# A change to a kernel

A Trainium2 kernel in Tile. Each change is traced through the code before it is run; then its result is given, and at the end why.

## The inputs

From the reference program:

~~~python
D_MODEL = 1024
BATCH = 1
SEQ = 512
DEPTH = 1
SSD_INNER = 2 * D_MODEL
SSD_HEAD_DIM = 64
SSD_HEADS = SSD_INNER // SSD_HEAD_DIM
SSD_GROUPS = 8
SSD_HEADS_PER_GROUP = SSD_HEADS // SSD_GROUPS
SSD_STATE = 128
SSD_CONV = 4
SSD_CHUNK = 128
SSD_CONV_DIM = SSD_INNER + 2 * SSD_GROUPS * SSD_STATE
SC_WIDTH = D_MODEL
SC_KERNEL = 3
N_EXPERTS = 64
TOP_K = 8
N_EXPERT_GROUPS = 8
TOPK_EXPERT_GROUPS = 4
D_EXPERT = 256
ROUTED_SCALE = 2.5
MOE_BLOCK = 128
LN_EPS = 1e-5
RMS_EPS = 1e-5
ALPHA = (2.0 * DEPTH) ** 0.25
BETA = (8.0 * DEPTH) ** -0.25
_IN_SIZES = (SSD_INNER, SSD_CONV_DIM, SSD_HEADS, SC_WIDTH, SC_WIDTH, SC_WIDTH, D_MODEL, D_MODEL)
IN_COLS = int(sum(_IN_SIZES))
IN_SPLITS = [int(v) for v in np.cumsum(_IN_SIZES)[:-1]]
kernel_name = "hybrid_ssd_shortconv_moe_block"
~~~

The reference program's inputs, by name, type and shape:

~~~text
x: float32 [1, 512, 1024]
c: float32 [1, 1024]
w_ada: float32 [1, 1024, 6144]
b_ada: float32 [1, 6144]
w_in: float32 [1, 1024, 11296]
ssd_conv_w: float32 [1, 4, 4096]
ssd_conv_b: float32 [1, 4096]
ssd_dt_bias: float32 [1, 32]
ssd_A_log: float32 [1, 32]
ssd_D: float32 [1, 32]
ssd_norm_w: float32 [1, 2048]
w_ssd_out: float32 [1, 2048, 1024]
sc_conv_w: float32 [1, 3, 1024]
w_sc_out: float32 [1, 1024, 1024]
w_o: float32 [1, 1024, 1024]
ln1_g: float32 [1, 1024]
ln1_b: float32 [1, 1024]
router_w: float32 [1, 1024, 64]
router_bias: float32 [1, 64]
w_gate: float32 [1, 64, 1024, 256]
w_up: float32 [1, 64, 1024, 256]
w_down: float32 [1, 64, 256, 1024]
sh_gate: float32 [1, 1024, 256]
sh_up: float32 [1, 1024, 256]
sh_down: float32 [1, 256, 1024]
ln2_g: float32 [1, 1024]
ln2_b: float32 [1, 1024]
~~~

## The kernel

This version passes the check below. Parts that the changes do not touch are left out, as marked.

~~~python
from contextlib import ExitStack
from itertools import chain, islice
import concourse.bass as bass
import concourse.tile as tile
from concourse import mybir
from concourse._compat import with_exitstack
F32 = mybir.dt.float32
FR = mybir.dt.float32r
BF = mybir.dt.bfloat16
I32 = mybir.dt.int32
AF = mybir.ActivationFunctionType
OP = mybir.AluOpType
AX = mybir.AxisListType
PSUM = bass.MemoryType.PSUM
DRAM = bass.MemoryType.DRAM
T, D, P = 512, 1024, 128
KD = D // P
NT = T // P
NH, G, NS, HP = 32, 8, 128, 4
E, FE = 64, 256
ALPHA = 2.0 ** 0.25
EPS = 1e-5
NPAGE = 14
NPAGB = 7
NST = 4
CAPS = ((1, 320), (4, 192), (3, 160), (4, 128), (15, 96), (13, 64), (20, 32), (NST, 128))
GRP = 2
XA = 3
NXG = 3
HOFF, LOFF = 0.5, 0.5
NH0 = 0
def LORD(n):
    return range(n - 1, -1, -1)
AHEAD = 14
NDEF = 2
FORD = "q0 q1 q2 q3 r0 r1 r2 r3 s0 s1 s2 s3"
NADA = 3
BEY = 100
ENG3 = ("PP", "VP", "VV", "VV")
NWK = 5
AD = "VVVV"
NCV = 4
SCP = 0
PSPLIT = ()
C_Z, C_X, C_B, C_C, C_DT = 0, 2048, 4096, 5120, 6144
C_SB, C_SC, C_SH, C_GA, C_GB = 6176, 7200, 8224, 9248, 10272
NCOL = 11296
@with_exitstack
def block_kernel(ctx: ExitStack, tc: tile.TileContext, a, out, dbg=None):
    nc = tc.nc
    dbg = dbg or {}
    V, S, PE, GP, SY = nc.vector, nc.scalar, nc.tensor, nc.gpsimd, nc.sync
    def dump(name, ap):
        if name in dbg:
            SY.dma_start(dbg[name], ap)
    const = ctx.enter_context(tc.tile_pool(name="const", bufs=1))
    pa = ctx.enter_context(tc.tile_pool(name="pages", bufs=NPAGE))
    hold = ctx.enter_context(tc.tile_pool(name="hold", bufs=1))
    hm = [hold.tile([P, 1024], FR, name="hm%d" % i, tag="hm", bufs=8) for i in range(8)]
    res = [hold.tile([P, 1024], F32, name="res%d" % i) for i in range(4)]
    wset = [tuple(hold.tile([P, 1024], FR, name="w%s%d" % (q, i)) for q in "hl") for i in range(3)]
    wring = list(wset)
    wkp = ctx.enter_context(tc.tile_pool(name="wk", bufs=NWK))
    dram = ctx.enter_context(tc.tile_pool(name="dram", bufs=1, space=DRAM))
    ps = ctx.enter_context(tc.tile_pool(name="ps", bufs=1, space=PSUM))
    work_cm = tc.tile_pool(name="work", bufs=1)
    work = work_cm.__enter__()
    def bank(tag, bufs, dt=F32):
        return ps.tile([P, 512], dt, name="ps_" + tag, tag=tag, bufs=bufs)
    def page(shape, dt=F32, pool=None):
        n = 1
        for q in shape:
            n *= q
        assert n == 1024
        return (pool or pa).tile([P, *shape], dt, name="pg", tag="pg")
    def wk():
        return wkp.tile([P, T], F32, name="wk")
    def rw(x):
        return x.bitcast(F32)
    def bc_rows(ap, n, parts=P):
        return bass.AP(tensor=ap.tensor, offset=ap.offset, ap=[[0, parts], [1, n]])
    jp = const.tile([P, P], F32, name="jp")
    GP.iota(jp, pattern=[[1, P]], base=0, channel_multiplier=-1, allow_small_or_imprecise_dtypes=True)
    ident = const.tile([P, P], F32, name="ident")
    V.tensor_scalar(ident, jp, 0.0, None, op0=OP.is_equal)
    tri = const.tile([P, P], F32, name="tri")
    V.tensor_scalar(tri, jp, 0.0, None, op0=OP.is_ge)
    ones = const.tile([P, P], F32, name="ones")
    V.memset(ones, 1.0)
    ones_g = const.tile([P, P], F32, name="ones_g")
    V.memset(ones_g, 1.0 / 256.0)
    epsc = const.tile([P, 1], F32, name="epsc")
    V.memset(epsc, EPS)
    def transpose(o, i, n=P):
        return PE.transpose(o, i, ident[:n, :n])
    def matmul3(o, lh, ll, rh, rl, start, stop):
        PE.matmul(o, lh, rh, start=start, stop=False)
        PE.matmul(o, lh, rl, start=False, stop=False)
        PE.matmul(o, ll, rh, start=False, stop=stop)
    def split_to(hi, lo, src, eng=None):
        S.activation(hi, src, AF.Copy)
        if eng is None:
            V.tensor_tensor(lo, src, rw(hi), op=OP.subtract)
        else:
            eng.tensor_tensor(lo, src, rw(hi), op=OP.subtract)
    def split(src, eng=None):
        w = wring.pop(0)
        wring.append(w)
        n = 1
        for q in src.shape[1:]:
            n *= q
        hi, lo = (t[:, :n] for t in w)
        if len(src.shape) == 3:
            hi, lo = (t.rearrange("p (a b) -> p a b", a=src.shape[1]) for t in (hi, lo))
        split_to(hi, lo, src, eng)
        return hi, lo
    def load_cols(w, c0):
        v = page([KD, P])
        SY.dma_start(v, w[:, c0:c0 + P].rearrange("(k p) n -> p k n", p=P))
        return v
    def ln_stats(src):
        st = const.tile([P, 2, 6], F32, name="bst", bufs=2)
        for i in range(2):
            V.bn_stats(st[:, i, :], src[:, i * 512:(i + 1) * 512])
        mv = const.tile([P, 2], F32, name="mv", bufs=2)
        V.bn_aggr(mv, st)
        rs = const.tile([P, 1], F32, name="rs", bufs=2)
        S.activation(rs, mv[:, 1:2], AF.Sqrt, bias=epsc, scale=1.0)
        rstd = const.tile([P, 1], F32, name="rstd", bufs=2)
        V.reciprocal(rstd, rs)
        return mv[:, 0:1], rstd
    vr = work.tile([P, 3, P], F32, name="vr")
    SY.dma_start(vr[:8, 2, :], a["c"].rearrange("o (k p) -> (o k) p", p=P))
    SY.dma_start(vr[8:24, 2, :], a["b_ada"][:, 0:2 * D].rearrange("o (k p) -> (o k) p", p=P))
    xt = []
    for t in range(NT):
        xt.append(page([D]))
        SY.dma_start(xt[t], a["x"][0, t * P:(t + 1) * P, :])
    win = {}
    def win_load(c0):
        win[c0] = load_cols(a["w_in"][0], c0)
    todo, loaded = [], {}
    def plan(key, fn):
        todo.append((key, fn))
    def take(key, ahead=4):
        while key is not None and key not in loaded:
            k_, fn = todo.pop(0)
            loaded[k_] = fn()
        while todo and len(loaded) < ahead:
            k_, fn = todo.pop(0)
            loaded[k_] = fn()
        return loaded.pop(key) if key is not None else None
    def win_cols(c0):
        return lambda: load_cols(a["w_in"][0], c0)
    def ada_cols(k):
        ws = []
        for i in range(2):
            ws.append(load_cols(a["w_ada"][0], i * D + k * P))
        return ws
    first = [C_X, C_X + P, C_B, C_C]
    awt = {0: ada_cols(0), 1: ada_cols(1)}
    wdt = work.tile([P, KD, NH], F32, name="wdt")
    with nc.allow_non_contiguous_dma(reason="narrow columns"):
        SY.dma_start(wdt, a["w_in"][0, :, C_DT:C_DT + NH].rearrange("(k p) n -> p k n", p=P))
    win_load(first[0])
    win_load(first[1])
    cps = bank("tr", 2)
    transpose(cps[:, :24], vr[:24, 2, :], 24)
    csz = work.tile([P, KD, 32], F32, name="csz")
    V.memset(csz, 0.0)
    cs = const.tile([P, KD], F32, name="cs")
    S.activation(cs, cps[:, :8], AF.Silu)
    V.tensor_copy(csz[:, :, 0], cs)
    bcol = const.tile([P, 2, KD], F32, name="bcol")
    V.tensor_copy(bcol, cps[:, 8:24].rearrange("p (i k) -> p i k", i=2))
    V.tensor_scalar(bcol[:, 1], bcol[:, 1], 1.0, None, op0=OP.add)
    m1 = const.tile([P, KD, 2], F32, name="m1")
    for t in range(NT):
        mu, rstd = ln_stats(xt[t])
        V.tensor_scalar(xt[t], xt[t], mu, rstd, op0=OP.subtract, op1=OP.mult)
    def hh(k):
        return hm[k // 2 * 2][:, k % 2 * T:k % 2 * T + T]
    def hl(k):
        return hm[k // 2 * 2 + 1][:, k % 2 * T:k % 2 * T + T]
    po_first = [bank("pj", 3) for _ in range(3)] + [bank("st", 1)]
    dtp = bank("y", 2)
    am2 = bank("y", 2)
    fw = {}
    ams = {}
    def ada_mm(k):
        if k + 2 < KD:
            awt[k + 2] = ada_cols(k + 2)
        if k == 0:
            win_load(first[2])
            win_load(first[3])
        am = am2[:, k % 2 * 256:k % 2 * 256 + 256]
        ws = awt.pop(k)
        for i in range(2):
            for half in range(2):
                for j in range(4):
                    kk = half * 4 + j
                    PE.matmul(am[32 * j:32 * j + 32, i * P:(i + 1) * P], csz[:, kk, :], ws[i][:, kk, :],
                              start=(half == 0), stop=(half == 1), tile_position=(0, 32 * j))
        ams[k] = wk()
        S.activation(ams[k][:, :256], am, AF.Copy)
    def h_chunk(k):
        am = am2[:, k % 2 * 256:k % 2 * 256 + 256]
        for i in range(2):
            PE.matmul(am[:, i:i + 1], ams[k][:, i * P:(i + 1) * P], ones[:, 0:1], start=True, stop=True)
        V.tensor_tensor(m1[:, k, :], am[:, :2], bcol[:, :, k], op=OP.add)
        tp = bank("tr", 2)
        for t in range(NT):
            transpose(tp[:, t * P:(t + 1) * P], xt[t][:, k * P:(k + 1) * P])
        hr = wk()
        V.tensor_scalar(hr, tp, m1[:, k, 1:2], m1[:, k, 0:1], op0=OP.mult, op1=OP.add)
        split_to(hh(k), hl(k), hr)
        j = k % 4
        PE.matmul(dtp[32 * j:32 * j + 32, :], wdt[:, k, :], hr, start=(k < 4), stop=(k >= 4),
                  tile_position=(0, 32 * j))
    ada_mm(0)
    h_chunk(0)
    for k in range(KD):
        if k + 1 < KD:
            ada_mm(k + 1)
        for i, c0 in enumerate(first):
            if k == 0:
                if i < 3:
                    fw[i] = split(win.pop(c0))
                else:
                    fw[i] = (page([KD, P], FR), page([KD, P], FR))
                    split_to(*fw[i], win.pop(c0))
            matmul3(po_first[i], fw[i][0][:, k, :], fw[i][1][:, k, :], hh(k), hl(k), k == 0, k == KD - 1)
            if i == 1 and k + 1 < KD:
                h_chunk(k + 1)
    def proj(src, o, xh, xl, parts=None):
        hi, lo = parts or split(src)
        for k in range(KD):
            matmul3(o, hi[:, k, :], lo[:, k, :], xh(k), xl(k), k == 0, k == KD - 1)
    def win_proj(c0, o, ahead=4):
        proj(take(c0, ahead), o, hh, hl)
    SY.dma_start(vr[:, 0, :], a["ssd_conv_w"][0].rearrange("k (t p) -> (k t) p", p=P))
# ... lines 242 to 247 left out
    cw = const.tile([P, 4, 32], F32, name="cw")
    V.tensor_copy(cw, vps[:, :P].rearrange("p (k t) -> p k t", k=4))
    vec = const.tile([P, 72], F32, name="vec")
# ... lines 251 to 253 left out
    dall = work.tile([P, NH], F32, name="dall")
    SY.dma_start(dall, bc_rows(a["ssd_D"], NH))
    dcol = const.tile([P, 16], F32, name="dcol")
    V.tensor_copy(dcol[0:64, :], dall[0:64].rearrange("p (t h) -> p t h", h=2)[:, :, 0])
    V.tensor_copy(dcol[64:128, :], dall[64:128].rearrange("p (t h) -> p t h", h=2)[:, :, 1])
    mod_d = dram.tile([12, 512], F32, name="mod_d")
    h2_d = dram.tile([T, D], F32, name="h2_d")
# ... lines 261 to 281 left out
    def mod_row(j):
        return bc_rows(mod_d[j:j + 1, :], D)
    yst, sst = {}, {}
    def ssd_load(g):
        od = work.tile([P, 2, NT - 1, P], F32, name="od")
        for i in range(2):
            for q in range(2):
                s2 = acs_d[g * HP + 2 * i + q:g * HP + 2 * i + q + 1, :]
                GP.dma_start(od[64 * q:64 * q + 64, i],
                             bass.AP(tensor=s2.tensor, offset=s2.offset + NH * P,
                                     ap=[[0, 64], [NH * P, NT - 1], [1, P]]))
        sst.setdefault(g, {})["od"] = od
    def ssd_proj(g):
# ... lines 295 to 302 left out
        for nm, c0, tl in (("x0", C_X + g * 256, 2 * g), ("x1", C_X + g * 256 + P, 2 * g + 1),
# ... lines 304 to 314 left out
            r = work.tile([P, T], F32, name="xbc", bufs=8)
# ... lines 316 to 318 left out
        for i in range(2):
# ... lines 320 to 326 left out
            r = work.tile([P, T], F32, name="zs", bufs=4)
# ... lines 328 to 330 left out
    def ssd_core(g):
# ... lines 332 to 337 left out
        def front(c):
            cs_ = slice(c * P, (c + 1) * P)
            last = c == NT - 1
            bc = work.tile([P, HP, P], F32, name="bc", bufs=2)
# ... lines 342 to 349 left out
            X = work.tile([P, HP, 64], F32, name="X", bufs=2)
            V.tensor_tensor(X, tp[:, 0:256].rearrange("p (h q) -> p h q", h=HP),
                            dt[:, c, hs, None].to_broadcast([P, HP, 64]), op=OP.mult)
            cbm = work.tile([P, P], F32, name="cbm", bufs=2)
            V.tensor_tensor(cbm, tp[:, 384:512], tri, op=OP.mult)
            Bt = Xd = None
            if not last:
                Bt = work.tile([P, P], F32, name="Bt", bufs=2)
                S.activation(Bt, tp[:, 256:384], AF.Copy)
                Xd = work.tile([P, HP, 64], F32, name="Xd", bufs=2)
                V.tensor_tensor(Xd, X, sdec[:, c, hs, None].to_broadcast([P, HP, 64]), op=OP.mult)
            e = work.tile([P, HP, P], F32, name="esc", bufs=2)
# ... lines 362 to 368 left out
        yt = work.tile([P, 2, NT, P], F32, name="yt", bufs=1)
        def back(c):
# ... lines 371 to 382 left out
            if c < NT - 1:
                PE.matmul(sp_[:, 0:256], Bt, Xd.rearrange("p h q -> p (h q)"), start=True, stop=True)
                Sn = work.tile([P, 256], F32, name="Sst", bufs=2)
# ... lines 386 to 435 left out
    def ya(j):
        return res[j // 2][:, j % 2 * T:j % 2 * T + T]
    def ya_part(qt):
        for j in range(KD):
            if j % 2 == 0:
                v = take(("ya", qt, j))
            o = bank("pj", 3)
            hi, lo = split(v[:, :, (j % 2) * P:(j % 2 + 1) * P])
            for k in range(4):
                yh, yl = yst[4 * qt + k]
                matmul3(o, hi[:, k, :], lo[:, k, :], yh, yl, k == 0, k == 3)
            if qt == 0:
                S.activation(ya(j), o, AF.Copy)
            else:
                V.tensor_tensor(ya(j), ya(j), o, op=OP.add)
            yield
    vst = {}
    def sc_conv(j):
        pc = bank("pj", 3)
        win_proj(C_SC + j * P, pc)
        c_sb = wk()
        S.activation(c_sb, pc, AF.Copy)
        yield
        ph = bank("pj", 3)
        win_proj(C_SH + j * P, ph)
        pr = wk()
        V.tensor_tensor(pr, ph, c_sb, op=OP.mult)
        uu = c_sb
        S.activation(uu, pr, AF.Copy, scale=scw[:, 2, j:j + 1])
        for s in (1, 2):
            V.scalar_tensor_tensor(uu[:, s:], pr[:, :T - s], scw[:, 2 - s, j:j + 1], uu[:, s:],
                                   op0=OP.mult, op1=OP.add)
        yield
        pb = bank("pj", 3)
        win_proj(C_SB + j * P, pb)
        V.tensor_tensor(uu, pb, uu, op=OP.mult)
        if j % 2 == 0:
            d0 = (page([2, T], FR), page([2, T], FR))
            for q in range(2):
                vst[j + q] = (d0[0][:, q, :], d0[1][:, q, :])
        vh, vl = vst[j]
        S.activation(vh, uu, AF.Copy)
        V.tensor_tensor(vl, uu, rw(vh), op=OP.subtract)
        yield
    def sc_all():
        for j in range(1, KD):
            yield from sc_conv(j)
    END = object()
    def drain(g):
        for _ in g:
            pass
    def zipper(*its):
        its = list(its)
        while its:
            for it in list(its):
                try:
                    next(it)
                except StopIteration:
                    its.remove(it)
    def ya_load(qt, j):
        def f():
            v = page([4, 256])
            SY.dma_start(v, a["w_ssd_out"][0, qt * 512:(qt + 1) * 512, j * P:j * P + 256]
                         .rearrange("(k p) n -> p k n", p=P))
            return v
        plan(("ya", qt, j), f)
    for g in range(G):
        for i, c0 in enumerate((C_X + g * 256, C_X + g * 256 + P, C_B + g * P, C_C + g * P,
                                C_Z + g * 256, C_Z + g * 256 + P)):
            if g > 0 or c0 not in first:
                plan(c0, win_cols(c0))
            if g == 1 and i < 3:
                plan((C_SC, C_SH, C_SB)[i], win_cols((C_SC, C_SH, C_SB)[i]))
            if g % 2 and g > 1 and i % 2 == 0:
                ya_load(g // 2 - 1, i)
        if g % 2 and g > 1:
            ya_load(g // 2 - 1, 6)
    for j in range(KD):
        for i, base in enumerate((C_SC, C_SH, C_SB)):
            if j:
                plan(base + j * P, win_cols(base + j * P))
        if 2 <= j < 6:
            ya_load(3, 2 * (j - 2))
    for j in range(KD):
        for base in (C_GA, C_GB):
            plan(base + j * P, win_cols(base + j * P))
    for j in range(KD):
        plan(("sc", j), lambda j=j: load_cols(a["w_sc_out"][0], j * P))
    g0 = ssd_proj(0)
    next(g0)
    dtb = work.tile([P, NH], F32, name="dtb")
    SY.dma_start(dtb, bc_rows(a["ssd_dt_bias"], NH))
    aneg = work.tile([P, NH], F32, name="aneg")
    SY.dma_start(aneg, bc_rows(a["ssd_A_log"], NH))
    S.activation(aneg, aneg, AF.Exp)
    V.tensor_scalar(aneg, aneg, -1.0, None, op0=OP.mult)
    dts = wk()
    S.activation(dts, dtp, AF.Copy)
    dtt = bank("tr", 2)
    for t in range(NT):
        transpose(dtt[:, t * P:(t + 1) * P], dts[:, t * P:(t + 1) * P])
    dt = const.tile([P, NT, NH], F32, name="dt")
    V.tensor_reduce(dt, dtt.rearrange("p (t j h) -> p t h j", t=NT, j=4), axis=AX.X, op=OP.add)
    V.tensor_tensor(dt, dt, dtb[:, None, :].to_broadcast([P, NT, NH]), op=OP.add)
    for _ in range(NCV):
        next(g0)
    sp = wk().rearrange("p (i t h) -> p i t h", i=4, t=NT)
    u, w1, lw, er = (sp[:, i] for i in range(4))
    S.activation(u, dt, AF.Abs)
    S.activation(u, u, AF.Exp, scale=-1.0)
    V.tensor_scalar(w1, u, 1.0, None, op0=OP.add)
    S.activation(lw, w1, AF.Ln)
    V.tensor_scalar(er, w1, 1.0, None, op0=OP.subtract)
    V.tensor_tensor(er, u, er, op=OP.subtract)
    V.reciprocal(w1, w1)
    V.tensor_tensor(er, er, w1, op=OP.mult)
    V.tensor_tensor(lw, lw, er, op=OP.add)
    V.scalar_tensor_tensor(dt, dt, 0.0, lw, op0=OP.max, op1=OP.add)
    dA = u
    V.tensor_tensor(dA, dt, aneg[:, None, :].to_broadcast([P, NT, NH]), op=OP.mult)
    cps2 = bank("tr", 2)
    PE.matmul(cps2[:, :P], tri, dA.rearrange("p t h -> p (t h)"), start=True, stop=True)
    PE.matmul(cps2[:, P:2 * P], ones, dA.rearrange("p t h -> p (t h)"), start=True, stop=True)
    acs = const.tile([P, NT, NH], F32, name="acs")
    V.tensor_copy(acs, cps2[:, :P].rearrange("p (t h) -> p t h", t=NT))
    atp = bank("tr", 2)
    transpose(atp[:, :P], acs.rearrange("p t h -> p (t h)"))
    acT = work.tile([P, P], F32, name="acT")
    V.tensor_copy(acT, atp[:, :P])
    acs_d = dram.tile([NT * NH, P], F32, name="acs_d")
    SY.dma_start(acs_d, acT)
    cdec = const.tile([P, NT, NH], F32, name="cdec")
    S.activation(cdec, cps2[:, P:2 * P].rearrange("p (t h) -> p t h", t=NT), AF.Exp)
    sdec = const.tile([P, NT, NH], F32, name="sdec")
    V.tensor_tensor(sdec, cps2[:, P:2 * P].rearrange("p (t h) -> p t h", t=NT), acs, op=OP.subtract)
    S.activation(sdec, sdec, AF.Exp)
    dump("dt", dt)
    dump("acs", acs)
    ssd_load(0)
    drain(g0)
    for g in range(1, G):
        ssd_load(g)
        its = [ssd_proj(g), ssd_core(g - 1)]
        if g == 1:
            its.insert(SCP, sc_conv(0))
        if g % 2 and g > 1:
            its.append(ya_part(g // 2 - 1))
        zipper(*its)
    sc_g = sc_all()
    core = ssd_core(G - 1)
    for _ in core:
        next(sc_g)
    work_cm.__exit__(None, None, None)
    rt = ctx.enter_context(tc.tile_pool(name="rt", bufs=1))
    pb_ = ctx.enter_context(tc.tile_pool(name="pageb", bufs=NPAGB))
    ada4, ada8 = ada_rows(4), ada_rows(8)
    ada = chain(islice(ada4, KD), islice(ada8, 2), ada4, islice(ada8, KD - 2))
    fill = [sc_g, ya_part(3)]
    while fill:
        for it in list(fill):
            if next(it, END) is END:
                fill.remove(it)
        next(ada, None)
    sgb = [page([2, T]) for _ in range(4)]
    for j in range(KD):
        pg = bank("pj", 3)
        win_proj(C_GA + j * P, pg)
        if j < NADA:
            next(ada, None)
        elif j == NADA:
            drain(ada)
            drain(ada8)
        sg = wk()
        S.activation(sg, pg, AF.Sigmoid)
        V.tensor_tensor(ya(j), ya(j), sg, op=OP.mult)
        pg = bank("pj", 3)
        win_proj(C_GB + j * P, pg)
        S.activation(sgb[j // 2][:, j % 2, :], pg, AF.Sigmoid)
    mt = [tuple(hm[2 * t + i].rearrange("p (k n) -> p k n", k=KD) for i in range(2)) for t in range(NT)]
    g1b = page([D], pool=pb_)
    SY.dma_start(g1b, mod_row(4))
    wo = []
    def wo_load():
        j = len(wo)
        r = page([D])
        SY.dma_start(r, a["w_o"][0, j * P:(j + 1) * P, :])
        if j < 5:
            pool = pb_ if j < 2 else pa
            wo.append((page([D], FR, pool), page([D], FR, pool)))
            split_to(*wo[j], r)
        else:
            wo.append(split(r))
    for j in range(KD):
        po = bank("pj", 3)
        proj(take(("sc", j)), po, lambda k: vst[k][0], lambda k: vst[k][1])
        sg = wk()
        V.tensor_tensor(sg, po, sgb[j // 2][:, j % 2, :], op=OP.mult)
        V.tensor_tensor(sg, sg, ya(j), op=OP.add)
        for t in range(NT):
            split_to(mt[t][0][:, j, :], mt[t][1][:, j, :], sg[:, t * P:(t + 1) * P])
        if j in (0, 1, 2, 4, 6):
            wo_load()
    while len(wo) < KD:
        wo_load()
    iota1 = rt.tile([P, P], BF, name="iota1")
    GP.iota(iota1, pattern=[[1, P]], base=1, channel_multiplier=0, allow_small_or_imprecise_dtypes=True)
    iota_e = rt.tile([P, E], F32, name="iota_e")
    GP.iota(iota_e, pattern=[[1, E]], base=0, channel_multiplier=0, allow_small_or_imprecise_dtypes=True)
    pcol = rt.tile([P, 1], F32, name="pcol")
    GP.iota(pcol, pattern=[[0, 1]], base=0, channel_multiplier=1, allow_small_or_imprecise_dtypes=True)
    stri = rt.tile([P, P], BF, name="stri")
    GP.tensor_scalar(stri, jp, 0.0, None, op0=OP.is_gt)
    onesb = rt.tile([P, P], BF, name="onesb")
    GP.memset(onesb, 1.0)
    identb = rt.tile([P, P], BF, name="identb")
    GP.tensor_copy(identb, ident)
    glt = rt.tile([P, 8, 8], F32, name="glt")
    GP.iota(glt, pattern=[[1, 8], [-1, 8]], base=0, channel_multiplier=0, allow_small_or_imprecise_dtypes=True)
    GP.tensor_scalar(glt, glt, 0.0, None, op0=OP.is_gt)
    kconst = rt.tile([P, E], F32, name="kconst")
    GP.tensor_scalar(kconst, iota_e, -1.0, 63.0, op0=OP.mult, op1=OP.add)
    GP.tensor_scalar(kconst[:, :NST], kconst[:, :NST], 64.0, None, op0=OP.subtract)
    own = rt.tile([P, E], F32, name="own")
    GP.tensor_copy(own[:E], ident[:E, :E])
    GP.tensor_copy(own[E:], ident[E:, E:])
    erep = rt.tile([E, P], BF, name="erep")
    GP.tensor_copy(erep, pcol[:E].to_broadcast([E, P]))
    caprow = rt.tile([P, E], F32, name="caprow")
    r_ = 0
    for n_, cap_ in CAPS:
        GP.memset(caprow[:, r_:r_ + n_], float(cap_))
        r_ += n_
    digit = rt.tile([P, 4], F32, name="digit")
    for i in range(4):
        GP.memset(digit[:, i:i + 1], float(E ** i))
    pm2 = rt.tile([P, P], F32, name="pm2")
    GP.memset(pm2, 0.0)
    rwr = wk().rearrange("p (k e) -> p k e", k=KD)
    SY.dma_start(rwr, a["router_w"][0].rearrange("(p k) e -> p k e", k=KD))
    rww = rt.tile([P, KD, 2, E], FR, name="rww")
    split_to(rww[:, :, 0, :], rww[:, :, 1, :], rwr)
    rbias = rt.tile([P, E], F32, name="rbias")
    SY.dma_start(rbias, bc_rows(a["router_bias"], E))
    selb = rt.tile([P, NT, E], BF, name="selb")
    pg = rt.tile([P, NT, 2, E], F32, name="pgt")
    pgT = rt.tile([P, NT, P], F32, name="pgT")
    posp = rt.tile([P, NT, E], F32, name="posp")
    NOTOK = 8192.0
    def pay_tile(name, n):
        p_ = rt.tile([P, NT, n, 6], BF, name=name)
        GP.memset(p_, 0.0)
        for t in range(NT):
            GP.tensor_copy(p_[:, t, :, 0], pcol.to_broadcast([P, n]))
            GP.memset(p_[:, t, :, 1], float(t * P) - NOTOK)
        return p_
    pays = pay_tile("pays", NST)
    pay = pay_tile("pay", E)
    def split3(dst, g, tmp):
        V.tensor_copy(dst[..., 0], g)
        V.tensor_tensor(tmp, g, dst[..., 0], op=OP.subtract)
        V.tensor_copy(dst[..., 1], tmp)
        V.tensor_tensor(dst[..., 2], tmp, dst[..., 1], op=OP.subtract)
    def piece(q, wg, wu, wd):
        if q < 4:
            r = page([2, 512])
            for i, w in enumerate((wg, wu)):
                SY.dma_start(r[:, :, i * FE:(i + 1) * FE],
                             w.rearrange("(p k) n -> p k n", k=KD)[:, 2 * q:2 * q + 2, :])
        else:
            r = page([D])
            SY.dma_start(r, wd.rearrange("(p k) n -> p k n", k=2)[:, q - 4, :])
        return r
    def xsplit(src_ap, dst=None, whole=False):
        hi, lo = dst or [None if whole and i else hold.tile([P, KD, P], F32 if whole else FR, name="xt", tag="hm", bufs=8)
                         for i in range(2)]
        sv = src_ap.rearrange("p (d k) -> p k d", k=KD)
        for q in range(2):
            tp = bank("tr", 2)
            for k in range(4):
                transpose(tp[:, k * P:(k + 1) * P], sv[:, 4 * q + k, :])
            tv = tp.rearrange("p (k n) -> p k n", k=4)
            sl_ = slice(4 * q, 4 * q + 4)
            if whole:
                S.activation(hi[:, sl_, :], tv, AF.Copy)
            else:
                split_to(hi[:, sl_, :], lo[:, sl_, :], tv)
        return hi, lo
    def act_t(o, whole):
        sg = rt.tile([P, FE], F32, name="sg", bufs=2)
        S.activation(sg, o[:, :FE], AF.Silu)
        V.tensor_tensor(sg, sg, o[:, FE:], op=OP.mult)
        tp = bank("tr", 2)
        av = sg.rearrange("p (f j) -> p j f", j=2)
        for j in range(2):
            transpose(tp[:, j * P:(j + 1) * P], av[:, j, :])
        aw = wkp.tile([P, 4, P], F32 if whole else FR, name="wkr", tag="wk")
        ah, al = aw[:, 0:2], aw[:, 2:4]
        tv = tp[:, :256].rearrange("p (j n) -> p j n", j=2)
        if whole:
            S.activation(ah, tv, AF.Copy)
        else:
            split_to(ah, al, tv)
        return ah, al
    def tiled(o, x, ws, start, stop):
        w = P // len(ws)
        for i, m in enumerate(ws):
            PE.matmul(o[w * i:w * i + w, :], x[:, w * i:w * i + w], m, start=start, stop=stop,
                      tile_position=(0, w * i))
    def ffn(blocks, xs, w, done, gp=False):
        es = sorted({e for b in blocks for e in b})
        split_e = sorted({b[0] for b in blocks if len(b) == 1})
        os_ = [bank("pj", 3) for _ in xs]
        for q in range(4):
            us = {e: w(e, q) for e in es}
            hl_ = {e: split(us[e], GP if gp or q in PSPLIT else None) for e in split_e}
            for o, (xh, xl), b in zip(os_, xs, blocks):
                for k in (2 * q, 2 * q + 1):
                    if len(b) == 1:
                        wh, wl = hl_[b[0]]
                        matmul3(o, xh[:, k, :], xl[:, k, :], wh[:, k % 2, :], wl[:, k % 2, :], k == 0, k == KD - 1)
                    else:
                        tiled(o, xh[:, k, :], [us[e][:, k % 2, :] for e in b], k == 0, k == KD - 1)
            if q == 3:
                acts = [act_t(o, len(b) > 1) for o, b in zip(os_, blocks)]
            yield
        us = [{e: w(e, 4 + j) for e in es} for j in range(2)]
        wdn = {e: [split(us[j][e], GP if gp or 4 + j in PSPLIT else None) for j in range(2)] for e in split_e}
        for i, ((ah, al), b) in enumerate(zip(acts, blocks)):
            for n in range(2):
                o = bank("y", 2)
                ns_ = slice(n * 512, (n + 1) * 512)
                for j in range(2):
                    if len(b) == 1:
                        wh, wl = wdn[b[0]][j]
                        matmul3(o, ah[:, j, :], al[:, j, :], wh[:, ns_], wl[:, ns_], j == 0, j == 1)
                    else:
                        tiled(o, ah[:, j, :], [us[j][e][:, ns_] for e in b], j == 0, j == 1)
                done(i, n, o)
    vecs = {}
    for nm, src in (("ln1_g", bc_rows(a["ln1_g"], D)), ("ln1_b", bc_rows(a["ln1_b"], D)),
                    ("sc2", mod_row(8)), ("sh2", mod_row(6))):
        vecs[nm] = page([D])
        SY.dma_start(vecs[nm], src)
    GP.tensor_scalar(vecs["sc2"], vecs["sc2"], 1.0, None, op0=OP.add)
    ra = []
    xts = []
    def norm(o, r, g, b):
        mu, rstd = ln_stats(r)
        V.scalar_tensor_tensor(o, r, mu, g, op0=OP.subtract, op1=OP.mult)
        V.scalar_tensor_tensor(o, o, rstd, b, op0=OP.mult, op1=OP.add)
    def out_proj(t):
        r = res[t]
        ra.append(r)
        SY.dma_start(r, a["x"][0, t * P:(t + 1) * P, :])
        S.activation(r, r, AF.Copy, scale=ALPHA)
        for n in range(2):
            o = bank("pj", 3)
            ns_ = slice(n * 512, (n + 1) * 512)
            for k in range(KD):
                matmul3(o, mt[t][0][:, k, :], mt[t][1][:, k, :], wo[k][0][:, ns_], wo[k][1][:, ns_],
                        k == 0, k == KD - 1)
            tm = wk()
            V.tensor_tensor(tm, o, g1b[:, ns_], op=OP.mult)
            if AD[t] == "P":
                GP.tensor_tensor(r[:, ns_], r[:, ns_], tm, op=OP.add)
            else:
                V.tensor_tensor(r[:, ns_], r[:, ns_], tm, op=OP.add)
    rsc = {}
    def norms(t):
        r = res[t]
        norm(r, r, vecs["ln1_g"], vecs["ln1_b"])
        if t == 0:
            dump("x1", r)
        h = page([D], pool=pb_)
        norm(h, r, vecs["sc2"], vecs["sh2"])
        S.activation(r, r, AF.Copy, scale=ALPHA)
        GP.dma_start(h2_d[t * P:(t + 1) * P, :], h)
        xh, xl = xsplit(h, mt[t])
        lp = bank("st", 1)
        for k in range(KD):
            PE.matmul(lp[:, :2 * E], xh[:, k, :], rww[:, k].rearrange("p i e -> p (i e)"), start=(k == 0), stop=False)
            PE.matmul(lp[:, :E], xl[:, k, :], rww[:, k, 0, :], start=False, stop=(k == KD - 1))
        sc = rt.tile([P, E], F32, name="r_sc", bufs=2)
        rsc[t] = sc
        V.tensor_reduce(sc, lp[:, :2 * E].rearrange("p (i e) -> p e i", i=2), axis=AX.X, op=OP.add)
        S.activation(sc, sc, AF.Sigmoid)
    def route(t):
        sc = rsc[t]
        bi = rt.tile([P, E], F32, name="r_bi")
        V.tensor_tensor(bi, sc, rbias, op=OP.add)
        srt = rt.tile([P, 8, 8], F32, name="r_srt")
        for g in range(8):
            V.max(srt[:, g, :], bi[:, g * 8:(g + 1) * 8])
        gs = rt.tile([P, 8], F32, name="r_gs")
        V.tensor_tensor(gs, srt[:, :, 0], srt[:, :, 1], op=OP.add)
        gt = rt.tile([P, 8, 8], F32, name="r_gt")
        eq = rt.tile([P, 8, 8], F32, name="r_eq")
        a_, b_ = gs[:, None, :].to_broadcast([P, 8, 8]), gs[:, :, None].to_broadcast([P, 8, 8])
        V.tensor_tensor(gt, a_, b_, op=OP.is_gt)
        V.tensor_tensor(eq, a_, b_, op=OP.is_equal)
        V.tensor_tensor(eq, eq, glt, op=OP.mult)
        V.tensor_tensor(gt, gt, eq, op=OP.add)
        rk = rt.tile([P, 8], F32, name="r_rk")
# ... lines 839 to 843 left out
        top = rt.tile([P, 8], F32, name="r_top")
        V.max(top, bi)
        V.match_replace(bi, in_to_replace=top, in_values=bi, imm_value=-3e38)
        sel = rt.tile([P, E], F32, name="r_sel")
        V.tensor_scalar(sel, bi, -2e38, None, op0=OP.is_lt)
        V.tensor_copy(selb[:, t], sel)
        sm = rt.tile([P, 1], F32, name="r_sm", bufs=2)
# ... lines 851 to 858 left out
        tmp = rt.tile([P, NST], F32, name="r_tmp")
# ... lines 860 to 864 left out
    def slots(*parts):
        oh = rt.tile([P, NT, P], BF, name="oh", bufs=2)
        w = min(n for _, n, _ in parts)
        i, tiles = 0, []
# ... lines 869 to 880 left out
        red = rt.tile([P, 2], F32, name="red", bufs=8)
        V.tensor_reduce(red, ip[:, :6].rearrange("p (a b) -> p a b", b=3), axis=AX.X, op=OP.add)
        idx = rt.tile([P, 1], I32, name="idx", bufs=4)
# ... lines 884 to 890 left out
    def expert_piece(sel_, q):
        return piece(q, *(a[nm][0, sel_].rearrange("o d f -> (o d) f") for nm in ("w_gate", "w_up", "w_down")))
    npart, tail = [0], [False]
    def expert(blocks, sl_, xs, w):
        res_ = []
        def done(b, n, o):
            _, red = sl_[b]
            if n == 0:
                res_.append((rt.tile([P, T], FR, name="oht", bufs=3), *ring[npart[0] % len(ring)]))
                npart[0] += 1
                tok = rt.tile([P, 1], F32, name="tok", bufs=2)
# ... lines 902 to 914 left out
    rsum = rt.tile([P, NT, 2], F32, name="rsum")
# ... lines 916 to 950 left out
    def shared(ts):
        def done(b, n, o):
            ns_ = slice(n * 512, (n + 1) * 512)
            tm = wk()
            V.tensor_tensor(tm, o, g2b[:, ns_], op=OP.mult)
            GP.tensor_tensor(ra[ts[b]][:, ns_], ra[ts[b]][:, ns_], tm, op=OP.add)
        drain(ffn([[0]] * len(ts), [mt[t] for t in ts], lambda e, q: shw[q], done, len(ts) > 1))
    def static_slots(e):
        return slots((pg[:, :, 0, e:e + 1], P, [pays[:, :, e, :]]))
# ... lines 960 to 968 left out
    cnt = rt.tile([P, E], F32, name="cnt")
    V.tensor_copy(cnt, cp[:, :E])
    key = rt.tile([P, E], F32, name="key")
    V.scalar_tensor_tensor(key, cnt, 64.0, kconst, op0=OP.mult, op1=OP.add)
    V.tensor_copy(key[:, :NST], kconst[:, :NST])
    scr = rt.tile([P, E], F32, name="scr")
    kcol = rt.tile([P, 1], F32, name="kcol")
    V.scalar_tensor_tensor(scr, key, 1.0, own, op0=OP.mult, op1=OP.mult, accum_out=kcol)
    ocol = rt.tile([P, 1], F32, name="ocol")
    V.scalar_tensor_tensor(scr, key, kcol, ones[:, :E], op0=OP.is_gt, op1=OP.mult, accum_out=ocol)
    pmb = rt.tile([E, E], BF, name="pmb")
# ... lines 980 to 984 left out
    eid = rt.tile([P, E], F32, name="eid")
    V.tensor_copy(eid, ep[:, :E])
    epk = rt.tile([P, E // 4, 4], F32, name="epk")
    V.tensor_tensor(epk, eid.rearrange("p (a b) -> p a b", b=4),
                    digit[:, None, :].to_broadcast([P, E // 4, 4]), op=OP.mult)
    epf = rt.tile([P, E // 4], F32, name="epf")
    V.tensor_reduce(epf, epk, axis=AX.X, op=OP.add)
    eidx = rt.tile([P, E // 4], I32, name="eidx")
    V.tensor_copy(eidx, epf)
    eregs = {}
    def rank(r):
        if r // 4 not in eregs:
            eregs[r // 4] = nc.values_load(eidx[0:1, r // 4:r // 4 + 1], engines=[mybir.EngineType.SP],
                                           min_val=0, max_val=E ** 4 - 1)
        return bass.ds(((eregs[r // 4] >> 6 * (r % 4)) & 63).with_bounds(min_val=0, max_val=E - 1), 1)
# ... lines 1000 to 1004 left out
    gtmp = rt.tile([P, NT, E], F32, name="gtmp")
    split3(pay[:, :, :, 3:6], pv4[:, :, 1], gtmp)
    NM = 8
    posr = rt.tile([P, NT, NM], F32, name="posr")
    V.tensor_scalar(posr, posp[:, :, :NM], 128.0, None, op0=OP.subtract)
    V.tensor_scalar(posr[:, :, 0:1], posr[:, :, 0:1], 128.0, None, op0=OP.subtract)
    def seg(r, n, m=1, v=None):
        return (posp if v is None else v)[:, :, r:r + m], n, [pay[:, :, r + i, :] for i in range(m)]
    def second(r):
        pc = rt.tile([P, NT, 1], F32, name="pc")
        V.tensor_scalar(pc, posp[:, :, r:r + 1], 128.0, None, op0=OP.subtract)
        return slots((pc, P, [pay[:, :, r, :]]))
    caps = [c for n, c in CAPS for _ in range(n)]
    of = {c: [r for r in range(E - NST) if caps[r] == c] for _, c in CAPS}
# ... lines 1019 to 1058 left out
    def need_s(n):
        while len(sl) < min(n, len(allb)):
            sl.append(allb[len(sl)][1]())
    def need_x(n):
        while len(xs) < min(n, len(allb)):
            i = len(xs)
            need_s(i + 1)
            xs.append(xsplit(sl[i][0], None, len(allb[i][0]) > 1))
            need_s(i + NXG)
    iota_t = rt.tile([P, T], F32, name="iota_t")
    GP.iota(iota_t, pattern=[[1, T]], base=0, channel_multiplier=0, allow_small_or_imprecise_dtypes=True)
    def beyond():
        ccol = rt.tile([P, 1], F32, name="ccol")
# ... lines 1072 to 1078 left out
        rem = rt.tile([P, E], F32, name="rem")
# ... lines 1080 to 1082 left out
        rb = rt.tile([P, E], BF, name="rb")
# ... lines 1084 to 1086 left out
        xTs = rt.tile([E, P], BF, name="xTs")
# ... lines 1088 to 1090 left out
        ostart = rt.tile([P, E], F32, name="ostart")
# ... lines 1092 to 1094 left out
        nov = rt.tile([P, 1], I32, name="nov")
        V.tensor_copy(nov, oend[:, E - 1:E])
        obase = rt.tile([P, E], F32, name="obase")
# ... lines 1098 to 1117 left out
    ocur = rt.tile([P, 1], F32, name="ocur")
    V.memset(ocur, 0.0)
    def overflow(o):
        m = rt.tile([P, E], F32, name="o_m")
        V.tensor_scalar(m, ostart, o, None, op0=OP.is_le)
        V.scalar_tensor_tensor(m, oend, o, m, op0=OP.is_gt, op1=OP.mult)
        scr3 = rt.tile([P, NT, E], F32, name="gtmp")
        acc = rt.tile([P, 2], F32, name="o_a")
        V.scalar_tensor_tensor(scr3[:, 0], m, 1.0, eid, op0=OP.mult, op1=OP.mult, accum_out=acc[:, 0:1])
        V.scalar_tensor_tensor(scr3[:, 0], m, 1.0, obase, op0=OP.mult, op1=OP.mult, accum_out=acc[:, 1:2])
        ei = rt.tile([P, 1], I32, name="o_e")
        V.tensor_copy(ei, acc[:, 0:1])
        off = rt.tile([P, 1], F32, name="o_o")
        V.scalar_tensor_tensor(off, o, 128.0, acc[:, 1:2], op0=OP.mult, op1=OP.subtract)
        pv = rt.tile([P, NT], F32, name="o_q")
# ... lines 1133 to 1135 left out
        po = rt.tile([P, NT, 6], BF, name="o_p")
        pof = rt.tile([P, NT, 6], F32, name="o_f")
# ... lines 1138 to 1146 left out
    def finish():
        os_, st = {}, {}
        def square(t):
            os_[t] = page([D])
            st[t] = const.tile([P, 4], F32, name="fst", bufs=4)
            V.tensor_scalar(st[t][:, 0:1], rsum[:, t, 0:1], rsum[:, t, 1:2], -1.0 / D, op0=OP.add, op1=OP.mult)
            S.activation(os_[t], ra[t], AF.Square, bias=st[t][:, 0:1], scale=1.0, accum_out=st[t][:, 1:2])
        def root(t):
            nmu, ss, rs, nb = (st[t][:, i:i + 1] for i in range(4))
            S.activation(rs, ss, AF.Sqrt, bias=epsc, scale=1.0 / D)
            V.reciprocal(rs, rs)
            if ENG3[t] != "VV":
                V.tensor_tensor(nb, nmu, rs, op=OP.mult)
                S.activation(os_[t], ra[t], AF.Identity, bias=nb, scale=rs)
        def scale(t):
            o, nmu, rs = os_[t], st[t][:, 0:1], st[t][:, 2:3]
            if ENG3[t] == "VV":
                V.scalar_tensor_tensor(o, ra[t], nmu, ln2g, op0=OP.add, op1=OP.mult)
                V.scalar_tensor_tensor(o, o, rs, ln2b, op0=OP.mult, op1=OP.add)
            else:
                e1, e2 = ({"V": V, "P": GP}[e] for e in ENG3[t])
                e1.tensor_tensor(o, o, ln2g, op=OP.mult)
                e2.tensor_tensor(o, o, ln2b, op=OP.add)
            SY.dma_start(out[0, t * P:(t + 1) * P, :], o)
# ... lines 1171 to 1182 left out
_INS = ["x", "c", "w_ada", "b_ada", "w_in", "ssd_conv_w", "ssd_conv_b", "ssd_dt_bias", "ssd_A_log", "ssd_D",
        "ssd_norm_w", "w_ssd_out", "sc_conv_w", "w_sc_out", "w_o", "ln1_g", "ln1_b", "router_w",
        "router_bias", "w_gate", "w_up", "w_down", "sh_gate", "sh_up", "sh_down", "ln2_g", "ln2_b"]
def kernel(**inputs):
# ... lines 1187 to 1191 left out
    for name in _INS:
        v = np.ascontiguousarray(inputs[name])
        arrays["in_%s_dram" % name] = v
        args[name] = nc.dram_tensor("in_%s_dram" % name, v.shape, mybir.dt.from_np(v.dtype),
                                    kind="ExternalInput").ap()
    out = nc.dram_tensor("out_0_dram", (1, T, D), F32, kind="ExternalOutput").ap()
# ... lines 1198 to 1202 left out
~~~

## The check

Each version is built for the chip and then run in the instruction-level simulator with its race detector on. The run must end, and the outputs must be finite and agree with the reference within bounds. A version can fail by a data race, a semaphore race, a deadlock, NaN or inf, wrong values, a read of memory that it has not written, or a refusal by the build. The simulator fills memory that was never written with NaN and refuses most reads of bytes that still belong to an earlier tile. Tile gives a tile its slot at its first write; tiles of one tag take their slots in the order in which the code first writes them, while other ready work may be reordered; a deadlock over slots is found when the kernel is built.

## Change 1, to the kernel above

~~~diff
--- before.py
+++ after.py
@@ -38,7 +38,7 @@
 BEY = 100
 ENG3 = ("PP", "VP", "VV", "VV")
 NWK = 5
-AD = "VVVV"
+AD = "PPPP"
 NCV = 4
 SCP = 0
 PSPLIT = ()
@@ -633,7 +633,7 @@
         V.tensor_tensor(sg, sg, ya(j), op=OP.add)
         for t in range(NT):
             split_to(mt[t][0][:, j, :], mt[t][1][:, j, :], sg[:, t * P:(t + 1) * P])
-        if j in (0, 1, 2, 4, 6):
+        if j in (0, 1, 2, 3, 4, 5, 6, 7):
             wo_load()
     while len(wo) < KD:
         wo_load()
~~~

### Trace

1. Hunk 1 sets `AD = "PPPP"`, so in `out_proj` the add of `tm` into `r[:, ns_]` goes to GP for all four t. It touches `res` and the `wk` tiles. Hunk 2 calls `wo_load()` after every j of 0..7 instead of 0, 1, 2, 4, 6. It touches page tag `pg` in `pa` (NPAGE = 14) and in `pb_` (7), plus the `wring` sets. The `while` then has nothing left to do.

2. Is the GP add legal? `GP.tensor_tensor(r[:, ns_], r[:, ns_], tm, op=OP.add)` has F32 SBUF operands. The PSUM bank `o` is read only by `V.tensor_tensor(tm, o, g1b...)`. The Trainium skill's GPSIMD reference bars GpSimd from PSUM. `r` is then read by `norm`, and Tile tracks that dependency. Nothing fails here.

3. Which wo uses which storage? `if j < 5` gives wo0 and wo1 page pairs in `pb_`, with `g1b` making 5 of 7. wo2, wo3 and wo4 take pairs in `pa`. wo5, wo6 and wo7 take `split(r)`, which rotates the three `wring` sets. Every `r = page([D])` is in `pa`.

4. Order of splits at the end of the new loop: proj5, wo5, proj6, wo6, proj7, wo7. With sets A, B, C and proj5 on A: wo5 B, proj6 C, wo6 A, proj7 B, wo7 C. The `proj` of j=7 therefore writes the set that holds wo5. These are single `hold` tiles, so the overwrite is an ordered write after write: proj7's split must follow wo5's split. `out_proj` would then read w_sc_out columns as `wo[5]`. That is a wrong-value fault if the run gets there. In the old code wo5..wo7 were split after proj7, so all three survived.

5. Can the pages be supplied in the new order? `take(("sc", j))` with ahead 4 enters with three loaded, adds sc j+3, then pops. So take(2) loads sc5, take(3) sc6 and take(4) sc7. First-write order in `pa` from j=2 becomes: sc5, r2, wo2h, wo2l, sc6, r3, wo3h, wo3l, sc7, r4, wo4h, wo4l, r5, r6, r7.

6. Which pages stay held until j=7? `vst` has four `d0` pairs, 8 pages, and every `proj` reads all k of them. `sgb[3]` is 1 page, last read at j=7. wo2 is 2 pages, read only in `out_proj`, which needs all j of `mt`. That makes 11.

7. First part of the queue: r2, wo2h, wo2l get slots as sc3, sc4, `sgb[1]` and others drain through the proj work of j=3..5. sc6 follows. For r3, wo3h, wo3l: 11 + 3 = 14, which fits once sc5, `sgb[2]` and sc6 have gone. j=5 needs only sc5. proj6's split writes set C, last used by proj4, so sc6 can be released early. These fit exactly.

8. Then r3 is released after its split and sc7 takes that slot: vst 8 + sgb3 1 + wo2 2 + wo3 2 + sc7 1 = 14, all slots. Next in order is r4. Which page can be released for it? sc7 is read by proj7's split, which by step 4 waits for wo5's split, which reads r5. r5 comes after r4, wo4h and wo4l in the tag order. `vst` and `sgb[3]` wait for proj7. wo2 and wo3 wait for `out_proj`, which needs proj7's part of `mt`. None can be released.

9. Does another order escape? If sc7 could be freed, 13 held pages would leave one slot for r4, and wo4h would still need a page. proj7's matmuls still need set B after wo5's split, hence r5. Every path returns to r5. The cycle is r4/wo4 slot → proj7 → wo5 split → r5 → r4/wo4 slot.

10. Why did the old order not close it? There wo3's load came at j=4, after take(4) had placed sc7, and wo5's split followed proj7. Work of j=5, 6, 7 could run with the 11 held pages plus sc loads, and then free `vst` for r3, wo3 and wo4. The count agrees with the passing code.

11. The other tags do not enter the cycle: `pj` has 3 banks and `wk` 5 tiles, each freed within its j. The left-out bodies (`ada_rows`, `ssd_proj` and others) are not needed for this count.

12. Ranking: the slot cycle over `pg` is certain and should be met at build time, before any value is computed. The overwritten wo5 would be the second fault. The GP adds are harmless. The forecast is a deadlock over page slots.

Verdict before the run: it deadlocks (chance of passing: 2 in 100).

### Result

The version deadlocked.

~~~text
DeadlockException: Deadlock detected!
Tile pg_5694 (needed by I-5695, InstDMACopy from kernel.py::621) is waiting for a slot of tag 'pg' (without tag= or offset=, a tile's tag is its name) of pool 'pages' (bufs=14); all of that tag's slots are held by pg_4153, pg_4154, pg_4445, pg_4446, pg_4773, pg_4774, pg_4928, pg_5604, pg_5605, pg_5650, pg_5651, pg_5655, pg_962, pg_963.
If the tiles on a line above must be live at the same time, raise bufs= for their tag or give some of them another tag.
  line 1198, in kernel: with tile.TileContext(nc) as tc:
~~~

## Trying a fix

Steps 8 and 9 found it: pg_5694, needed by I-5695 at line 621, is r4; the fourteen holders fit step 8's count, pg_5655 likely sc7. Calls 5 and 6 put ring splits before proj7; dropping them also cures step 4's overwritten wo5.

~~~diff
--- before.py
+++ after.py
@@ -634,5 +634,5 @@
         for t in range(NT):
             split_to(mt[t][0][:, j, :], mt[t][1][:, j, :], sg[:, t * P:(t + 1) * P])
-        if j in (0, 1, 2, 3, 4, 5, 6, 7):
+        if j in (0, 1, 2, 3, 4, 7):
             wo_load()
     while len(wo) < KD:
~~~

Proj7's split no longer waits for wo5, so sc7 frees its page and proj7 then frees `vst` and `sgb[3]` for r4 and wo4. wo5, wo6 and wo7 take three different sets after proj7. The risk is the tight point before sc7: 11 held pages plus r3, wo3h and wo3l make exactly 14, and r3 must leave for sc7. No tile is added, and the GP adds stay legal, so a pass is likely. Chance of passing: 90 in 100.

The patched version passed the check.

The run confirms that the deadlock is gone and that the values agree, with hunk 1 and the patched hunk 2 in place; hunk 1 was not run alone, and the patched version was not run on a chip. The patch cures the fault. It gives up the `wo_load()` calls at j=5 and j=6; the one at j=7 does what the `while` would do. Storage of their own for wo5 and wo6 in `wo_load` would be another place, at a cost in space; it was not run.

## Why change 1 failed

The deciding rule comes from the Tile facts under the check: tiles of one tag are first written in code order, so a load that waits for a slot holds back every later load of its tag. Before the change, no `split(r)` of `wo_load` came before the last `proj`. That `proj` therefore needed no later page, and could free `vst` and `sgb[3]` for the loads still waiting.

On a chip. The build stops while the instructions are being ordered, so no program exists and nothing reaches a chip.

The trace in hindsight. The cause was reached before the run: steps 8 and 9 decided it, on the ring order of step 4. The second fault, the overwritten `wo[5]` of step 4, recounts from the code but was not seen in a run, since the build stopped first. The patched version does not have it, because all three ring splits follow the last `proj`. It keeps `AD = "PPPP"` and passed, which agrees with step 2 on the GP adds. The deciding steps rested on no left-out lines.

To carry over. When page loads are moved earlier in a loop that also draws splits from a rotating set, check whether a later split in that ring must follow a load queued behind a full tag whose slots wait for that split, and whether it overwrites a set still to be read.
